# A change to a kernel

A Trainium2 kernel in raw Bass. Each change is traced through the code before it is run; then its result is given, and at the end why.

## The inputs

From the reference program:

~~~python
D_MODEL = 1024
BATCH = 1
SEQ = 512
DEPTH = 2
N_MIXERS = 2
N_NSA_LAYERS = (DEPTH + N_MIXERS - 1) // N_MIXERS
N_DIFF_LAYERS = DEPTH // N_MIXERS
REL_BUCKETS = 32
REL_MAX_DIST = 128
N_BIAS_MAPS = 16
NSA_HEADS = 16
NSA_GROUPS = 4
NSA_HPG = NSA_HEADS // NSA_GROUPS
NSA_HEAD_DIM = D_MODEL // NSA_HEADS
NSA_WIDTH = NSA_HEADS * NSA_HEAD_DIM
NSA_KV = NSA_GROUPS * NSA_HEAD_DIM
CMP_BLOCK = 32
CMP_STRIDE = 16
CMP_HIDDEN = 2 * NSA_HEAD_DIM
SEL_BLOCK = 64
SEL_TOPK = 8
WINDOW = 512
NSA_QBLOCK = 64
NSA_SPLIT_SIZES = [NSA_WIDTH] + [NSA_KV] * 6 + [3 * NSA_HEADS, NSA_WIDTH]
NSA_IN = sum(NSA_SPLIT_SIZES)
DIFF_HEADS = 8
DIFF_HALF = D_MODEL // (2 * DIFF_HEADS)
DIFF_VDIM = 2 * DIFF_HALF
DIFF_WIDTH = DIFF_HEADS * DIFF_VDIM
DIFF_IN = 4 * DIFF_WIDTH
DIFF_QBLOCK = 128
NEG = -1e30
BIG = 1e9
EPS = 1e-6
GRID_W = 64
NA_WIN_ROWS = 8
NA_WIN_COLS = 16
NA_HEADS = 16
NA_HEAD_DIM = D_MODEL // NA_HEADS
MLA_HEADS = 16
MLA_Q_RANK = 384
MLA_KV_RANK = 256
MLA_NOPE = 64
def setup_inputs(seed=0):
    out = dict(first_inputs(seed))
    for name, value in second_inputs(seed + 1).items():
        if name != "x":
            out[name + "_2"] = value
    return out
def setup_inputs(seed=0):
    import zlib
    import numpy as np
    out = dict(_drawn_inputs(seed))
    spreads = {}
    factors = {'diff_lambda_k1': 3.055,
     'diff_lambda_k2': 2.743,
     'norm_g_2': 6.584,
     'na_rpb_2': 8.0,
     'mla_q_norm_2': 8.0,
     'mla_kv_norm_2': 8.0,
     'ple_norm_2': 115.894}
    for name, (base, spread) in spreads.items():
        noise = np.random.default_rng([zlib.crc32(name.encode()), seed]).standard_normal(out[name].shape)
        drawn = base * np.exp(spread * noise) if base else spread * noise
        out[name] = __import__('jax').numpy.asarray(drawn.astype(out[name].dtype))
    for name, factor in factors.items():
        out[name] = (out[name] * factor).astype(out[name].dtype)
    return out
~~~

## The kernel

This version passes the check below. Parts that the changes do not touch are left out, as marked.

~~~python
from contextlib import ExitStack
import numpy as np
import concourse.bass as bass
from concourse import mybir
F32 = mybir.dt.float32
F32R = mybir.dt.float32r
ALU = mybir.AluOpType
ACT = mybir.ActivationFunctionType
AX = mybir.AxisListType.X
P = 128
D = 1024
T = 512
NT = T // P
KC = D // P
# ... lines 15 to 19 left out
HEADS = 16
# ... lines 21 to 86 left out
def _program(nc, A, out):
    with ExitStack() as ctx:
# ... lines 89 to 207 left out
        nsa_flow = Flow("nsa", branched_steps(HEADS // 2), 2, shift=0)
# ... lines 209 to 245 left out
        def pt_home(f, d, low):
            if f is not nsa_flow:
# ... lines 248 to 250 left out
        def pt_offset(f, r, m):
            if f is nsa_flow:
# ... lines 253 to 307 left out
        def _(sp):
# ... lines 309 to 324 left out
            for n in range(SLOTS, N_UNITS):
# ... lines 326 to 338 left out
                if n == NSA_OUT + 3:
                    sp.wait_ge(nsa_flow.pv, nsa_flow.steps)
                if n != RUNS["mla_out"]["unit"]:
                    sp.wait_ge(used, count)
                for f in (nsa_flow, na_flow, mla_flow):
# ... lines 344 to 1068 left out
        def out_place(f):
            if f is na_flow:
                return spare[:, 0:2 * T]
            return at(N_OUT, 2 * T) if f is nsa_flow else gain[1][:, 0:2 * T]
        def out_bank(f, g):
            return 6 if f is nsa_flow else 6 + g % 2
# ... lines 1075 to 1077 left out
        def score_products(f, i, m):
# ... lines 1079 to 1082 left out
            if f is nsa_flow:
# ... lines 1084 to 1100 left out
        def value_place(f, d, m, kt):
            u = f.list[2 * d][0]
            if f is nsa_flow:
# ... lines 1104 to 1119 left out
        def factor_of(f, i, m):
            if f is not nsa_flow:
# ... lines 1122 to 1125 left out
        Z_FIRST = 6
        Z_BANK = 7
        def z_step(t):
            return max(0, KC * (t + 1) - Z_FIRST - 1) // 2 * 2 + 1
# ... lines 1130 to 1132 left out
        def z_fill(pe, first, count):
            b = SLOT[Z_UNIT]
            for c in range(first, min(first + count, KC * KC)):
                t, k = divmod(c, KC)
                if k == 0:
                    pe.wait_ge(z_ready, t + 1)
                    if t == 0:
                        pe.wait_ge(cmp_shifted, 1)
                    else:
                        pe.wait_ge(z_taken, t)
                col = t % 2 * D + k * P
                for nth, (w, u) in enumerate(((w_hi, u_lo), (w_lo, u_hi), (w_hi, u_hi))):
                    mm = nc.tensor.matmul(bank(Z_BANK), w[b][:, col:col + P], u[:, k * T:(k + 1) * T],
                                          start=(k == 0 and nth == 0), stop=(k == KC - 1 and nth == 2))
                if k == KC - 1:
                    mm.then_inc(z_done, 1)
# ... lines 1149 to 1163 left out
        def z_take(act, t):
            act.wait_ge(z_done, t + 1)
            if t >= 3:
                act.wait_ge(nsa_flow.gated, 2 * (t - 2))
            nc.scalar.activation(z_home(t), bank(Z_BANK), ACT.Silu).then_inc(z_taken, 1)
        def pair_tensor(pe, f):
            B = f.branches
            def scores(i):
                if f is nsa_flow and i == 0:
                    pe.wait_ge(bank_free["dve"], 4 + RUNS["nsa_k"]["taken"] + 4)
                if i >= 2:
                    pe.wait_ge(f.taken, 2 * i - 2)
                products = [score_products(f, i, m) for m in range(2)]
                for nth in range(3):
                    for m in range(2):
                        mm = nc.tensor.matmul(score_place(f, i, m), *products[m][nth], start=(nth == 0),
                                              stop=(nth == 2 and f is not mla_flow))
                        if nth == 2 and f is not mla_flow:
                            mm.then_inc(f.scored, 1)
            def rotary_scores(steps):
                for i in steps:
                    if i % 8 == 0:
                        pe.wait_ge(rope_q_lo, i // 8 + 1)
                products = [(i, m, rotary_products(f, i, m)) for i in steps for m in range(2)]
                for nth in range(3):
                    for i, m, pairs in products:
                        mm = nc.tensor.matmul(score_place(f, i, m), *pairs[nth], start=False, stop=(nth == 2))
                        if nth == 2:
                            mm.then_inc(f.scored, 1)
            def turn(i):
                n = keys(f, i)
                if f is nsa_flow and i == 0:
                    pe.wait_ge(cmp_pct_taken, 4)
                for m in range(2):
                    pe.wait_ge(f.p, 2 * i + m + 1)
                    if i >= 1:
                        pe.wait_ge(f.low, 2 * i + m - 1)
                    elif f.last:
                        pe.wait_ge(bank_free["dve"], last_taken(f, m))
                    for kt in range(n // P):
                        tr = nc.tensor.transpose(psum[:, 4 + m, kt * P:(kt + 1) * P], p_map(f, i, m, n)[:, kt * P:(kt + 1) * P], ident[:])
                    tr.then_inc(f.turned, 1)
            def values(d, m):
                g, br = d // B, d % B
                u, h = f.list[2 * d][0], f.list[2 * d][1]
                pe.wait_ge(f.low, 4 * d + m + 3)
                held = 1 if f is nsa_flow else 2
                if m == 0 and br == 0 and g >= held:
                    pe.wait_ge(f.out_sum, 2 * (g - held) + 2)
                if f.last and m == 0 and g < 2:
                    pe.wait_ge(bank_free["dve"], last_taken(f, 2 + g))
                o = psum[:, out_bank(f, g), m * 2 * P:(m + 1) * 2 * P]
                few, more = (f.list[2 * d + r][3] for r in range(2))
                shared = [kt for kt in more if kt in few]
                order = shared + [kt for kt in few + more if kt not in shared]
                for kt in order:
                    a, b = (tiles.index(kt) if kt in tiles else None for tiles in (few, more))
                    dst = o.rearrange("p (r c) -> p r c", r=2) if kt in shared else o[:, P:2 * P] if a is None else o[:, 0:P]
                    for nth, low in enumerate((True, False)):
                        mm = nc.tensor.matmul(dst, value_place(f, d, m, kt), pt_pair(f, pt_step(f, 2 * d) // 2, low, m, a, b),
                                              start=(br == 0 and m == 0 and kt == order[0] and nth == 0),
                                              stop=(br == B - 1 and m == 1 and kt == order[-1] and nth == 1),
                                              skip_group_check=True)
                if f is nsa_flow and br == 0:
                    j, kv = u % 4, 2 * (u // 4) + m
                    for place in (N_PC, N_PCT):
                        c = place + kv * T + 2 * h * P
                        mm = nc.tensor.matmul(o, split[:, N_VZ + (kv * 4 + j) * P:N_VZ + (kv * 4 + j + 1) * P],
                                              split[:, c:c + 2 * P], start=False, stop=False, skip_group_check=True)
                mm.then_inc(f.pv, 1)
            if f is nsa_flow:
                z_fill(pe, 0, Z_FIRST)
                for g in range(3):
                    compress_turn_tensor(pe, g)
            for i in range(-f.shift, f.steps + LAG + 2 - f.shift, 2):
                steps = [n for n in (i, i + 1) if 0 <= n < f.steps]
                for n in steps:
                    scores(n)
                if f is mla_flow:
                    rotary_scores(steps)
                    if i < LAG:
# ... lines 1245 to 1250 stand in the diff
                    turn(i - LAG)
                if f.last and i == LAG:
                    last_keys(pe, f, LAG)
                d = (i + f.shift) // 2 - LAG
                if d >= 0:
                    values(d, 0)
                    values(d, 1)
                if i == f.steps and not f.shift:
                    first_output(pe, f, 0)
# ... lines 1260 to 1266 stand in the diff
                    first_output(pe, f, 1)
            first_output(pe, f, 2)
            first_output(pe, f, 3)
        def pair_vector(dve, f):
            B = f.branches
            def score(i):
                u, n = f.list[i][0], keys(f, i)
                if f is not mla_flow and i % (4 * B) == 0:
                    dve.wait_ge(f.strip[u % 2], 32 * (u // 2 + 1))
                if i >= 4:
                    dve.wait_ge(f.turned, 2 * i - 6)
                for m in range(2):
                    dve.wait_ge(f.scored, 2 * i + m + 1)
                    nc.vector.tensor_tensor_reduce(
                        out=p_map(f, i, m, n), in0=score_bank(i, m, n), in1=bias_of(f, i, m), scale=-1.0,
                        scalar=BIG, op0=ALU.add, op1=ALU.min, accum_out=stat_of(neg_max, i, m)).then_inc(f.taken, 1)
            def inverse(i):
                dve.wait_ge(f.exp, 2 * i + 2)
                nc.vector.reciprocal(stat_of(inv, i, 0, 2), stat_of(row_sum, i, 0, 2)).then_inc(f.inv, 1)
            def low(i):
                n = keys(f, i)
                for m in range(2):
                    dve.wait_ge(f.high, 2 * i + m + 1)
                    nc.vector.tensor_tensor(pt_map(f, i, m, n, True), bank(4 + m, n), pt_map(f, i, m, n).bitcast(F32),
                                            ALU.subtract).then_inc(f.low, 1)
            def add_out(g):
                dve.wait_ge(f.low_out, g + 1)
                if g >= 2:
                    dve.wait_ge(f.gated, g - 1)
                for m in range(2):
                    nc.vector.tensor_tensor(sum_place(f, g, slice(64 * m, 64 * m + 64)),
                                            psum[0:64, out_bank(f, g), m * 2 * P:(m + 1) * 2 * P],
                                            out_place(f)[64:P, m * 2 * P:(m + 1) * 2 * P], ALU.add).then_inc(f.out_sum, 1)
            for i in range(f.steps + LAG + 5):
                if f.last and i in (1, LAG):
                    last_keys_low(dve, f, 16 if f is mla_flow else 10, i // 2)
                if f.last and i == LAG + 1:
                    inverse(LAG - 1)
                    inverse(LAG)
                    last_keys_low(dve, f, 16 if f is mla_flow else 10, 2)
                if f is nsa_flow and i == 2:
                    compress_turned_low(dve, 3)
                if 0 <= i - LAG - 1 < f.steps:
                    low(i - LAG - 1)
                j = i - LAG - 5 - 2 * (B - 1)
                if j >= 0 and j % (2 * B) == 0:
                    add_out(j // (2 * B))
                if 0 <= i - 2 < f.steps and not (f.last and i in (LAG + 1, LAG + 2)):
                    inverse(i - 2)
                if i < f.steps:
                    score(i)
                if f is mla_flow and i == 0:
                    rope_add(dve, 2)
                    rope_add(dve, 3)
                if f is mla_flow and i in (6, 7):
                    rope_low_part(dve, i - 4)
                if f.last and i == LAG + 1:
                    last_keys_low(dve, f, 16 if f is mla_flow else 10, 3)
        def pair_scalar(act, f):
            B = f.branches
            def high(i):
                n = keys(f, i)
                for m in range(2):
                    act.wait_ge(f.turned, 2 * i + m + 1)
                    if i >= 4 and m == 0:
                        act.wait_ge(f.pv, 2 * (i // 2 - 1))
                    nc.scalar.activation(pt_map(f, i, m, n), bank(4 + m, n), ACT.Copy).then_inc(f.high, 1)
            def low_out(g):
                act.wait_ge(f.pv, 2 * B * (g + 1))
                if f is mla_flow and g == 0:
                    act.wait_ge(rope_q_lo, 4)
                if g >= 1:
                    act.wait_ge(f.out_sum, 2 * g)
                nc.scalar.activation(out_place(f)[64:P, 0:T], psum[64:P, out_bank(f, g), :], ACT.Copy).then_inc(f.low_out, 1)
            if f is na_flow:
                used, count = consumed(BEFORE[RUNS["na_out"]["unit"] + 2])
                act.wait_ge(used, count)
                load_strips(act, f, 1)
            for i in range(f.steps + LAG + 4):
                if f is nsa_flow:
# ... lines 1347 to 1354 stand in the diff
                        split_high(act, NSA_OUT, i - f.steps + 4, 4)
                if 0 <= i - 1 < f.steps:
# ... lines 1357 to 1362 stand in the diff
                    split_high(act, RUNS["mla_out"]["unit"], i - 10, 4)
                if f.last and i in (1, LAG):
                    last_keys_high(act, f, i // 2)
                if f.last and i == LAG + 1:
                    last_keys_high(act, f, 2)
                    high(0)
                    last_keys_high(act, f, 3)
                if (1 if f.last else 0) <= i - LAG < f.steps:
                    high(i - LAG)
                if i == (f.steps if f is na_flow else f.steps + LAG - 1):
                    split_high(act, RUNS[f.name + "_out"]["unit"] + 1)
                if f is not nsa_flow and i >= 18 and i % 8 == 2:
                    t = (i - 18) // 8
                    act.wait_ge(f.gated, 4 * t + 4)
                    load_x(act, x_scratch, (t,))
                j = i - LAG - 4 - 2 * (B - 1)
                if j >= 0 and j % (2 * B) == 0:
                    low_out(j // (2 * B))
        def in_columns(part, u, h, n):
            o = split[:, part + u * T:part + (u + 1) * T]
            edge, _ = rotated(o)
            return o[:, 192:448] if h == 1 else o[:, 64:192] if n == 1 else edge
        def o_part(g, n):
            o = sum_place(na_flow, g)
            if g % 2 == 1:
                return o
            return o[:, P:2 * P] if n == 1 else o[:, 0:P].rearrange("p (s c) -> p s c", s=2)
        def pair_pool(pool, f):
            B = f.branches
            def normalise(i):
                n = keys(f, i)
                pool.wait_ge(f.inv, i + 1)
                for m in range(2):
                    nc.gpsimd.tensor_scalar(p_map(f, i, m, n), p_map(f, i, m, n), stat_of(inv, i, m), factor_of(f, i, m),
                                            ALU.mult, ALU.mult).then_inc(f.p, 1)
            def gate_out(g):
                u, h = f.group(g)
                o, c = sum_place(f, g), u * T + h * 2 * P
                z = x[:, c:c + 2 * P]
                if f is nsa_flow:
                    pool.wait_ge(z_taken, u + 1)
                    z = z_home(u)[:, h * 2 * P:(h + 1) * 2 * P]
                pool.wait_ge(f.out_sum, 2 * g + 2)
                nc.gpsimd.tensor_tensor(o, o, z, ALU.mult).then_inc(f.gate_step, 1)
                pool.wait_ge(f.gate_step, 2 * g + 1)
                places = [(o, split[:, QH + c:QH + c + 2 * P], split[:, QL + c:QL + c + 2 * P])]
                if f is na_flow:
                    places = [(o_part(g, n), in_columns(QH, u, h, n), in_columns(QL, u, h, n)) for n in range(2 - h)]
                for o_, hi_, lo_ in places:
                    ins = nc.gpsimd.tensor_scalar(hi_, o_, 1.0, 1.0, ALU.mult, ALU.mult)
                ins.then_inc(f.gate_step, 1)
                pool.wait_ge(f.gate_step, 2 * g + 2)
                for o_, hi_, lo_ in places:
                    ins = nc.gpsimd.tensor_tensor(lo_, o_, hi_.bitcast(F32), ALU.subtract)
                ins.then_inc(f.gated, 1)
            for i in range(2, f.steps + LAG + 5):
                if i - 2 < f.steps - (1 if f is na_flow else 0):
                    normalise(i - 2)
                if f is na_flow and i == f.steps:
                    normalise(f.steps - 1)
                if f is nsa_flow:
                    for t in range(2, KC):
                        if i - z_step(t - 2) - 5 in (0, 1):
                            z_low_part(pool, t, i - z_step(t - 2) - 5)
                    if f.steps - 3 <= i <= f.steps:
                        split_low(pool, NSA_OUT, i - f.steps + 3)
                    if i == f.steps + LAG + 2:
                        split_low(pool, NSA_OUT + 1)
                if f is mla_flow and 16 <= i < 24:
                    split_low(pool, RUNS["mla_out"]["unit"], i - 16, 8)
                if f is mla_flow and i == f.steps + LAG + 2:
                    split_low(pool, RUNS["mla_out"]["unit"] + 1)
                j = i - LAG - 5 - 2 * (B - 1)
                late = f is nsa_flow and j // (2 * B) % 2 == 1 and j < f.steps - 2 * B
                if j >= 0 and j % (2 * B) == (3 if late else 0):
                    gate_out(j // (2 * B))
                if f is na_flow and i in (f.steps, f.steps + 2):
                    for part in range(i - f.steps, i - f.steps + 2):
                        split_low(pool, RUNS["na_out"]["unit"] + 1, part)
        N_KC, N_X, N_CONST, N_CB, N_HID, N_MX = 16384, 18432, 22400, 22656, 24704, 24704 + 248
# ... lines 1443 to 2044 left out
        def _(pe):
# ... lines 2046 to 2058 left out
            pair_tensor(pe, nsa_flow)
            project_tensor(pe, "nsa_out", gated_by=nsa_flow, only=(0,), begun=True)
            project_by_tile(pe, "nsa_out", nsa_flow, {(0, 2): lambda: turn_tile(pe, diff_chain, 0), (0, 3): lambda: turn_tile(pe, diff_chain, 1)})
# ... lines 2062 to 2093 left out
        def _(act):
# ... lines 2095 to 2111 left out
            load_strips(act, nsa_flow, 0)
            load_strips(act, nsa_flow, 1)
# ... lines 2114 to 2122 left out
            pair_scalar(act, nsa_flow)
            act.wait_ge(nsa_flow.taken, 2 * nsa_flow.steps)
            load_gain(act, 2)
            split_next(act, "nsa_out", 0, 0)
            act.wait_ge(nsa_flow.gated, 2 * KC)
# ... lines 2128 to 2192 left out
        def _(pool):
# ... lines 2194 to 2199 left out
            pair_pool(pool, nsa_flow)
# ... lines 2201 to 2221 left out
        def _(dve):
# ... lines 2223 to 2242 left out
            pair_vector(dve, nsa_flow)
# ... lines 2244 to 2375 left out
~~~

## The check

Each version is built for the chip and then run in the instruction-level simulator with its race detector on. The run must end, and the outputs must be finite and agree with the reference within bounds. A version can fail by a data race, a semaphore race, a deadlock, NaN or inf, wrong values, a read of memory that it has not written, or a refusal by the build. The simulator fills memory that was never written with NaN and refuses most reads of bytes that still belong to an earlier tile.

## Change 1, to the kernel above

~~~diff
--- before.py
+++ after.py
@@ -1245,6 +1245,8 @@
                         last_keys(pe, f, (i + 1) // 2 + 1)
                 elif f.last and i <= LAG:
                     last_keys(pe, f, (i + 1) // 2)
+                if f is nsa_flow:
+                    z_fill(pe, Z_FIRST + i, 1)
                 if i == f.steps + 2 - f.shift:
                     first_output(pe, f, 0 if f.shift else 1)
                 if 0 <= i - LAG < f.steps:
@@ -1260,7 +1262,7 @@
                 if 0 <= i + 1 - LAG < f.steps:
                     turn(i + 1 - LAG)
                 if f is nsa_flow:
-                    z_fill(pe, Z_FIRST + i, 2)
+                    z_fill(pe, Z_FIRST + i + 1, 1)
                     if i == 0:
                         compress_turn_tensor(pe, 3)
                 if i == f.steps + 2 - f.shift and f.shift:
@@ -1347,8 +1349,6 @@
                     if i == 2:
                         compress_turned_high(act, 3)
                     for t in range(KC):
-                        if i == z_step(t) + 2:
-                            z_take(act, t)
                         if t >= 2 and i == z_step(t - 2) + 3:
                             z_high_part(act, t)
                     if f.steps - 4 <= i < f.steps:
@@ -1357,6 +1357,10 @@
                     exps(act, f, i - 1)
                     if f is not mla_flow and i % (4 * B) == 0 and i // (4 * B) + 1 < HEADS // 2:
                         load_strips(act, f, i // (4 * B) + 1)
+                if f is nsa_flow:
+                    for t in range(KC):
+                        if i == z_step(t) + 1:
+                            z_take(act, t)
                 if f is mla_flow and i in (5, 6):
                     rope_high_part(act, i - 3)
                 if f is mla_flow and 10 <= i < 14:
~~~

### Trace

1. Hunks in order.
 - PE trip `i`: one chunk, `z_fill(pe, Z_FIRST + i, 1)`, now stands between the scores and `turn(i - LAG)`. It touches bank 7, `z_ready`, `z_taken`.
 - PE, end of trip: the old pair shrinks to `z_fill(pe, Z_FIRST + i + 1, 1)`.
 - ACT: `z_take` at `z_step(t) + 2` is removed from ahead of `exps`.
 - ACT: `z_take` at `z_step(t) + 1` is added after `exps(act, f, i - 1)` and before `high(i - LAG)`. It touches bank 7, `z_home(t)`, `z_taken`, `gated`.

2. Chunk coverage. nsa has `shift=0`, so PE trips are even. The prologue does c=0..5. Trip 0 does 6 and 7, trip 2 does 8 and 9, trip 56 does 62 and 63. From trip 58 on, `min(first + count, KC * KC)` makes both ranges empty. Each chunk runs once and in order, so `start` at k=0 and `stop` at k=7 fall as before.

3. Positions. `z_step(t)` is max(0, 8t+1)//2*2+1, which is 1, 9, 17, ... 57, or 8t+1. Chunk 8t+7 is thus the second call of trip 8t, and `z_done` reaches t+1 there. Chunk 8t+8 is the first call of trip 8t+2, and it waits `z_ready` at t+2 and `z_taken` at t+1. The new `z_take(t)` is at ACT index 8t+2.

4. Does the early wait close a cycle? In trip 8t+2 the PE stops ahead of `turn(8t+2-LAG)`. ACT at index 8t+2 runs `exps(8t+1)`, then `z_take(t)`, and only then `high(8t+2-LAG)`, which needs that turn. Left at its old place, `z_take` would have followed that `high`, and the loop would have closed. The fourth hunk breaks it.

5. What must ACT pass to get there? `high(8t+1-LAG)` needs the second turn of trip 8t, which is complete. Its `pv` wait is for values of d = n//2-2, issued no later than trip 8t if LAG is 2 or 3 (LAG's definition is left out; the uses `i in (1, LAG)` with `i // 2` suggest one of these). `exps(8t+1)` presumably needs DVE `score(8t+1)`, as its body is left out. That score waits `turned` at 2(8t+1)-6 = 16t-4, meaning steps through 8t-3, also turned by trip 8t. PE `scores(8t+3)` itself already waits `taken` 16t+4, which includes `score(8t+1)`.

6. First trip by hand. PE trip 0: scores 0 and 1, c=6, c=7 (`z_done`=1), `compress_turn_tensor(pe, 3)`. Trip 2: scores 2 and 3, then c=8 waits `z_taken` 1. ACT index 2: `compress_turned_high(act, 3)` is served by trip 0, then `exps(1)`, then `z_take(0)` with `z_done` 1 met. `turn(0)`'s `cmp_pct_taken` wait comes after c=8 and is not needed by `z_take(0)`.

7. The `gated` wait: `z_take(t)`, t≥3, needs 2(t-2), the last group being g=2t-5. Its values end at PE trip 4g+2+2·LAG = 8t-18+2·LAG, its `low_out` is at ACT 8t-14+LAG, and its late gate is at Pool 8t-10+LAG. All precede ACT 8t+2. For t=3: trip 10, ACT 12, Pool 16, against ACT 26 (LAG 2). For t=7 the take is at 58, Pool's gate at 48. Pool's normalises up to there need exps far below 57.

8. `z_ready`, waited on half a trip earlier for a new t at trip 8t-6. Pool's `z_low_part` for t runs at 8t-10 and 8t-9, and ACT's `z_high_part` at 8t-12. Pool at 8t-9 needs `normalise(8t-11)`, scored in trip 8t-12. Nothing there needs the turns of trip 8t-6. The counts for t=0 and t=1 come from omitted code.

9. Bank 7 hazards. For t≥1, PE overwrites it at k=0 only after `pe.wait_ge(z_taken, t)`, and ACT reads it only after `act.wait_ge(z_done, t + 1)`. `nsa_flow` outputs use bank 6 and its turns banks 4 and 5, so the interleaving puts no second group into bank 7. The PSUM page of the Trainium skill confines a `first_mm` clear to its bank and written quadrants, so an open z group survives the transposes.

10. Are weights overwritten early? `z_high_part(t)` stays at 8(t-2)+4, still behind `z_take(t-2)` at 8(t-2)+2 on ACT, whose `z_done` t-1 wait covers the last reader of that half.

11. `z_home(t)` is written earlier. For t≥3, gated 2(t-2) covers u=t-3, consistent with three homes. For t<3, `z_home` is left out. The write of t=0 loses the earlier `turned` wait of `high(2-LAG)`, and whether an old reader relied on that cannot be seen. The Pool reader is held by `pool.wait_ge(z_taken, u + 1)`.

12. Weighing. No cycle, count error or bank reuse appears. The riskiest new access is chunk 8t+8 overwriting bank 7 before the turns, closed by the `z_taken` wait together with `z_take` moved ahead of `high`. The remaining doubt is the unseen home of z tiles 0 to 2. The forecast is a pass.

Verdict before the run: it passes the check (chance of passing: 88 in 100).

### Result

The version passed the check. It also gave the right result on a Trainium2 chip.

## Why change 1 passed

A near version deadlocked:

~~~text
DeadlockException: Deadlock detected!
simulate(): machine quiescent with 26 timeline(s) still parked — deadlock:
  core 0 I-114: parked on SemWait { wait: SyncWait { sync_type: semaphore, id: 108, ant_name: Some("z_done"), wait_mode: sem_ge_imm, wait_value: Some(3), wait_reg: None }, receive_overhead_ns: 0 }
  core 0 I-12385: parked on SemWait { wait: SyncWait { sync_type: semaphore, id: 142, ant_name: Some("nsa_inv"), wait_mode: sem_ge_imm, wait_value: Some(10), wait_reg: None }, receive_overhead_ns: 35 }
[cut]
~~~

From that version to this one:

~~~diff
--- before.py
+++ after.py
@@ -1350,6 +1350,4 @@
                         compress_turned_high(act, 3)
                     for t in range(KC):
-                        if i == z_step(t) + 2:
-                            z_take(act, t)
                         if t >= 2 and i == z_step(t - 2) + 3:
                             z_high_part(act, t)
@@ -1360,4 +1358,8 @@
                     if f is not mla_flow and i % (4 * B) == 0 and i // (4 * B) + 1 < HEADS // 2:
                         load_strips(act, f, i // (4 * B) + 1)
+                if f is nsa_flow:
+                    for t in range(KC):
+                        if i == z_step(t) + 1:
+                            z_take(act, t)
                 if f is mla_flow and i in (5, 6):
                     rope_high_part(act, i - 3)
~~~

The place most easily broken is chunk 8t+8. `z_fill(pe, Z_FIRST + i, 1)` now waits `z_taken` at t+1 in PE trip 8t+2, before that trip's turns. ACT meets the wait because `z_take(act, t)` sits at index `z_step(t) + 1` = 8t+2, ahead of `high(i - LAG)`. Its `z_done` t+1 comes from chunk 8t+7, the last z chunk of trip 8t.

The near version kept `z_take` at `z_step(t) + 2` = 8t+3. For t=1, PE in trip 10 waits `z_taken` 2 before `turn(10 - LAG)`. ACT at index 10 waits in `high(10 - LAG)` for that turn, and would reach `z_take(1)` only at index 11. DVE at index 11 stops in `low(10 - LAG)` ahead of `inverse(9)`, so Pool's `normalise(9)` stays at `nsa_inv` 10, as printed. `z_done` stands at 2, so a wait for 3 stays parked; that waiter is likely in omitted code, since ACT has not reached `z_take(2)`.

Trip 2 did not lock. With LAG 2, `high(0)` at index 2 would have closed the loop already, so the message points to LAG 3, where index 2 has no `high`. The deciding rule comes from the code: queues that run in order must not wait round a circle.

The trace in hindsight. The forecast was right. Step 4 decided it, supported by step 5: it named the exact cycle that the near run then met.

Step 4 is false for t=0 in "the loop would have closed": with LAG 3, ACT index 2 has no `high`, and the first loop is t=1, trip 10. Step 11 is false in "loses the earlier `turned` wait of `high(2-LAG)`": that is `high(-1)`, which never runs, so nothing was lost.

Step 7's sample used LAG 2. For LAG 3 and t=3 the places are trip 12, ACT 13 and Pool 17, still before 26; for t=7 Pool's gate is at 49, not 48, still before 58.

Steps 5, 8 and 11 leaned on omitted code: the `exps` body, the first `z_ready` counts and the z homes, where "three homes" was a guess. The simulator pass and the right chip result leave no fault showing there.

To carry over. When a wait is moved ahead of work on one in-order queue, find the instruction that satisfies it on the other queue and check that nothing before it there needs the work now delayed. Test the first trip in which the lagged stages are all active, since the earliest trips may have no such stage.
